# A change to a kernel

A Trainium2 kernel in raw Bass. Each change is traced through the code before it is run; then its result is given, and at the end why.

## The inputs

From the reference program:

~~~python
D_MODEL = 1024
BATCH = 1
SEQ = 2048
DEPTH = 2
GRID_W = 64
CTX_LEN = 256
D_MIX = 1024
FOUR_GROUPS = 4
FOUR_DIM = 64
D_FOUR = FOUR_GROUPS * FOUR_DIM
NA_HEADS = 6
NA_HEAD_DIM = 64
D_NA = NA_HEADS * NA_HEAD_DIM
NA_KH = 8
NA_KW = 16
GLA_HEADS = 4
GLA_DK = 48
GLA_DV = 96
D_GLA_K = GLA_HEADS * GLA_DK
D_GLA_V = GLA_HEADS * GLA_DV
GLA_RANK = 16
GLA_TAU = 16.0
GLA_CHUNK = 64
ROPE_BASE = 10000.0
EPS = 1e-6
IN_SIZES = (D_FOUR, D_FOUR, D_NA, D_NA, D_NA, D_NA, D_GLA_K, D_GLA_K, D_GLA_V, D_GLA_V, GLA_RANK, GLA_RANK)
D_IN = sum(IN_SIZES)
IN_SPLITS = tuple(int(s) for s in np.cumsum(IN_SIZES)[:-1])
_first_inputs = first_inputs
_narrow_inputs = first_inputs
DEPTH_2 = 1
N_HEADS = 8
HEAD_DIM = 64
ATTN_WIDTH = N_HEADS * HEAD_DIM
DILATIONS = ((128, 1), (512, 4), (2048, 16))
BLK = 128
ROPE_THETA = 10000.0
GMLP_GROUPS = 4
GMLP_WIDTH = D_MODEL // 2
GMLP_GROUP_DIM = GMLP_WIDTH // GMLP_GROUPS
CHUNK = 128
IN_COLS = 4 * ATTN_WIDTH + 3 * GMLP_WIDTH
def setup_inputs(seed=0):
    out = dict(first_inputs(seed))
    for name, value in second_inputs(seed + 1).items():
        if name != "x":
            out[name + "_2"] = value
    return out
def setup_inputs(seed=0):
    import zlib
    import numpy as np
    out = dict(_drawn_inputs(seed))
    spreads = {}
    factors = {'ctx': 3.016,
     'q_norm_2': 8.0,
     'k_norm_2': 8.0,
     'ln_v_g_2': 5.587,
     'ln_v_b_2': 6.109,
     'b_spatial_2': 2.918,
     'g_ple_2': 2.861,
     'b_ple_gate_2': 2.991}
    for name, (base, spread) in spreads.items():
        noise = np.random.default_rng([zlib.crc32(name.encode()), seed]).standard_normal(out[name].shape)
        drawn = base * np.exp(spread * noise) if base else spread * noise
        out[name] = __import__('jax').numpy.asarray(drawn.astype(out[name].dtype))
    for name, factor in factors.items():
        out[name] = (out[name] * factor).astype(out[name].dtype)
    return out
~~~

## The kernel

This version passes the check below. Parts that the changes do not touch are left out, as marked.

~~~python
import math
import numpy as np
import concourse.bass as bass
from concourse import mybir
from contextlib import contextmanager
F32 = mybir.dt.float32
F32R = mybir.dt.float32r
I32 = mybir.dt.int32
ALU = mybir.AluOpType
ACT = mybir.ActivationFunctionType
AX = mybir.AxisListType
D = 1024
KC = D // 128
LX, LC = 2048, 256
LT = LX + LC
NT = LT // 128
# ... lines 17 to 19 left out
D_FOUR, D_NA, D_GK, D_GV = 256, 384, 192, 384
NA_H, NA_D = 6, 64
GRID = 64
ROWS = LX // GRID
KH, KW = 8, 16
GH, GDK, GDV, RANK, CH = 4, 48, 96, 16, 64
NCH = LT // CH
CM = 12
TM = 1024 + D_NA + D_GV
# ... lines 29 to 35 left out
class Phase:
    def __init__(self, nc, name):
        self.nc, self.name = nc, name
    def sb(self, name, shape, dt=F32):
        return self.nc.alloc_sbuf_tensor(f"{self.name}_{name}", list(shape), dt)
    def ps(self, name, shape=(128, 512)):
        return self.nc.alloc_psum_tensor(f"{self.name}_{name}", list(shape), F32)
    def sem(self, name):
        return self.nc.alloc_semaphore(f"{self.name}_{name}")
# ... lines 45 to 85 left out
def ada_phase(nc, io, keep, tokens):
    with phase(nc, "ada") as P:
# ... lines 88 to 96 left out
        c_in, b_in, c_ok, rows_ok, cols_ok, mm_ok = [P.sem(s) for s in ("c_in", "b_in", "c_ok", "rows_ok", "cols_ok", "mm_ok")]
# ... lines 98 to 143 left out
                    nc.vector.tensor_tensor(keep["scale"][:, :, s], tp[:, 16 + s:32:2], nw[:, :], ALU.mult)
# ... lines 145 to 149 left out
def decay_sums(io, hh, d):
    flat = io["branch"].rearrange("a t c -> (a t c)")
    return flat[0:4 * 128 * LT].rearrange("(x p t) -> x p t", p=128, t=LT)[2 * hh + d, :, :]
class Rotation:
    def __init__(self, P, nc, io, tables, chunks):
        self.nc, self.io, self.chunks = nc, io, chunks
# ... lines 156 to 179 left out
    def dve(self, dve, n, a, z):
        nc, r = self.nc, self.at[n]
        t = self.bank[r % 2]
        if r == 0:
            dve.wait_ge(self.table_in, 32)
        dve.wait_ge(self.rot_mm, r + 1)
        if n in self.rank:
            dve.wait_ge(self.rank_out[self.rank[n] % 2], 32 * (self.rank[n] // 2 + 1))
        nc.vector.tensor_tensor(z[:, :], z[:, :], self.cs[:, a:a + 512], ALU.mult)
        nc.vector.tensor_tensor(t[:, :], t[:, :], self.sn[:, a:a + 512], ALU.mult)
        dve.drain()
        nc.vector.tensor_tensor(z[:, :], z[:, :], t[:, :], ALU.add).then_inc(self.rot_ok, 1)
class Modulation:
    def __init__(self, P, nc, io, keep, area):
        self.nc, self.io, self.keep = nc, io, keep
# ... lines 195 to 204 left out
        self.bc = P.sb("mbc", [128, 2 * KC])
        self.nw = P.sb("mnw", [128, KC])
        self.sums = P.ps("msums", (128, 1024))
        self.cols, self.rows = self.sums[:, 0:512], self.sums[:, 512:1024]
        self.w_in = [P.sem(f"mw_in{j}") for j in range(3)]
        (self.w_used, self.one_ok, self.b_in, self.col_in, self.acc_ok, self.red_mm, self.row_ok, self.g_out) = [P.sem(n) for n in (
            "mw_used", "mone_ok", "mb_in", "mcol_in", "macc_ok", "mred_mm", "mrow_ok", "mg_out")]
    def pool(self, pool):
        io, D2 = self.io, 2 * D
# ... lines 214 to 276 left out
    def row(self, dve, j):
# ... lines 278 to 285 left out
    def dve(self, dve, n):
        j, p = (n - self.start) // self.period, (n - self.start) % self.period
        if p == 1 and 1 <= j <= self.NG:
            self.row(dve, j - 1)
        if 0 <= j < len(self.chunks) and p >= 1:
            for k in range(3 * p - 3, min(3 * p, KC)):
                self.step(dve, j, k)
    def columns(self, dve):
        nc, bc = self.nc, self.bc
# ... lines 295 to 299 left out
            nc.vector.tensor_tensor(self.keep["scale"][:, :, s], self.cols[:, 16 + s:32:2], bc[:, KC:2 * KC], ALU.add)
        dve.drain()
        for s in range(2):
            nc.vector.scalar_tensor_tensor(self.keep["scale"][:, :, s], self.keep["scale"][:, :, s], 1.0, self.nw[:, :], ALU.add, ALU.mult)
def norm_transpose(P, nc, src, hT, ident, eps, groups, scale_of, shift_of, ahead=None, normed=False):
# ... lines 305 to 318 left out
    rows = lambda g, n: src(g).rearrange("(t p) d -> p t d", p=128)[:, 4 * (g % 4):4 * (g % 4) + n, :]
    with nc.Block() as block:
# ... lines 321 to 336 left out
        def act_evac(act, g):
            n = groups[g]
            for k in range(1, KC, 2):
                act.wait_ge(tp_ok, KC * g + k + 1)
                lo_taken(act, g, k)
                act.activation(tm[k % 4][:, 0:128 * n], tp[k % 4][:, 0:128 * n], ACT.Identity,
                               scale=scale_of(k, g), bias=shift_of(k, g))
# ... lines 344 to 346 left out
        def _(act):
            for g, n in enumerate(groups):
# ... lines 349 to 355 left out
                act.activation(ss[:, g % 2, 4:4 + n], ss[:, g % 2, 0:n], ACT.Sqrt,
                               scale=1.0 / D, bias=eps[:, 0:1]).then_inc(ss_ok, 1)
# ... lines 358 to 412 left out
def norm_project_cm(P, nc, tokens, hT, ident, scale_of, shift_of, normed, ahead, w, dst, ends, area, rotation, mod=None):
# ... lines 414 to 417 left out
    first, last_use = [u[0] for u in used], [u[-1] for u in used]
# ... lines 419 to 434 left out
    with nc.Block() as block:
        @block.sync
        def _(sp):
            def rows(h):
# ... lines 439 to 626 left out
class DecaySums:
    def __init__(self, P, nc, l, io, tiles):
        self.nc, self.l, self.io = nc, l, io
# ... lines 630 to 635 left out
    def place(self, u):
        a = 512 * (u // 4)
        return u // 2 % 2, u % 2, a, min(512, LT - a)
# ... lines 639 to 645 left out
        l, io = self.l, self.io
        self.ranks(sp, 0)
        for hh in range(2):
# ... lines 649 to 651 left out
    def store(self, sp, u):
        hh, d, a, w = self.place(u)
        sp.wait_ge(self.b_ok, u + 1)
        sp.dma_start(decay_sums(self.io, hh, d)[:, a:a + w], self.g[:, 0:w]).then_inc(self.b_out, 16)
# ... lines 656 to 669 left out
    def act(self, act, u):
        hh, d, a, w = self.place(u)
        g, s = self.g[:, 0:w], self.s[:, 0:w]
        act.wait_ge(self.g_mm, u // 4 + 1)
        if u:
            act.wait_ge(self.b_out, 16 * u)
        act.activation(g, self.bank[u % 4][:, 0:w], ACT.Identity, bias=self.ba[:, 2 * d + hh:2 * d + hh + 1]).then_inc(self.g_ev, 1)
        act.drain()
        act.activation(s, g, ACT.Abs)
        act.drain()
        act.activation(s, s, ACT.Exp, scale=-1.0)
        act.drain()
        act.activation(s, s, ACT.Ln, bias=1.0).then_inc(self.ln_ok, 1)
    def dve(self, dve, u):
        hh, d, a, w = self.place(u)
        g, s, nc = self.g[:, 0:w], self.s[:, 0:w], self.nc
        dve.wait_ge(self.ln_ok, u + 1)
        nc.vector.scalar_tensor_tensor(s, g, 0.0, s, ALU.min, ALU.subtract)
        dve.drain()
        if d == 0:
            nc.vector.tensor_tensor_scan(g, self.start[:, 0:w], s, 0.0, ALU.mult, ALU.add).then_inc(self.b_ok, 1)
        else:
            nc.vector.tensor_tensor_scan(g[:, ::-1], self.start[:, 0:w], s[:, ::-1], 0.0, ALU.mult, ALU.add).then_inc(self.b_ok, 1)
    def finished(self, sp):
        sp.wait_ge(self.b_out, 16 * 20)
def project_tm(P, nc, hT, first, w, dst, widths, funcs, tiles, heads=None, spatial=None, decays=None):
# ... lines 696 to 812 left out
class Neighbourhood:
    def __init__(self, P, last):
        self.last = last
# ... lines 816 to 821 left out
        self.q_in, self.k_in, self.pad_ok, self.pad_in, self.pad_out, self.t_in, self.z_ok = [P.sem(s) for s in (
# ... lines 823 to 829 left out
    def load_tokens(self, eng, io):
        eng.dma_start(self.q[:, :, :], io["zcm"][2:5, :, 0:LX if self.last else LT].rearrange("c p t -> p c t")).then_inc(self.q_in, 16)
        eng.dma_start(self.kk[:, :, :], io["zcm"][5:8, :, :].rearrange("c p t -> p c t")).then_inc(self.k_in, 16)
# ... lines 833 to 843 left out
    def scale(self, nc, pool):
        pool.wait_ge(self.z_ok, 1)
        pool.wait_ge(self.q_in, 16)
        for c in range(3):
            nc.gpsimd.tensor_scalar(self.q[:, c, :], self.q[:, c, :], NA_D ** -0.5, None, ALU.mult)
    def bias(self, nc, dve):
# ... lines 850 to 861 left out
def fourier_phase(nc, l, io, keep, na):
    with phase(nc, f"four{l}") as P:
# ... lines 864 to 874 left out
        fx_in, w_in, d1_in, d2_in, w2_mm, w2_ok, ab_mm, ab_dve, ab_act, y_mm, y_ev, o_mm, o_ev = [P.sem(s) for s in (
# ... lines 876 to 884 left out
        with nc.Block() as block:
            @block.sync
            def _(sp):
                sp.dma_start(dch[:, :, :, :], io["dft_ch"]).then_inc(w_in, 16)
                sp.dma_start(wf[:, :, :], io["w_four"][l:l + 1, :, :, :].rearrange("a p k n -> p (a k) n")).then_inc(w_in, 16)
                sp.dma_start(fx[:, :, 0:LF], io["zcm"][0:2, :, 0:LF].rearrange("c p t -> p c t")).then_inc(fx_in, 16)
# ... lines 891 to 921 left out
            def _(pe):
# ... lines 923 to 950 left out
                for n in range(NO):
# ... lines 952 to 964 left out
                    last.then_inc(o_mm, 1)
            @block.vector
            def _(dve):
# ... lines 968 to 974 left out
                for n in range(NO):
                    dve.wait_ge(o_mm, n + 1)
# ... lines 977 to 989 left out
def neighbourhood_phase(nc, l, io, keep, na, pre):
    with phase(nc, f"na{l}") as P:
# ... lines 992 to 1002 left out
        (v_in, s_mm, m_ok, e_ok, ta_mm, tb_mm, ta_ev, tb_ev, pv_mm, ot_ev, back_mm, pz_ok, o_ev) = [P.sem(s) for s in (
            "v_in", "s_mm", "m_ok", "e_ok", "ta_mm", "tb_mm", "ta_ev", "tb_ev", "pv_mm", "ot_ev", "back_mm", "pz_ok", "o_ev")]
# ... lines 1005 to 1010 left out
        for i in range(0 if na.last else LC // 128):
            tiles.append((LX + 128 * i, 0, 0, 0, False))
        units = [(i, h) for i in range(len(tiles)) for h in range(NA_H)]
# ... lines 1014 to 1019 stand in the diff
            out = [(0, j, 128, j * 128, w0 // 2 + j) for j in range(wl // 128)]
            out += [(1, j, 128, wl + j * 128, NX + j) for j in range(2)]
# ... lines 1022 to 1024 left out
        with nc.Block() as block:
            @block.sync
            def _(sp):
                sp.dma_start(v[:, :, :], io["ztm"][:, 1024:1024 + D_NA].rearrange("(t p) c -> p t c", p=128)).then_inc(v_in, 16)
# ... lines 1029 to 1036 left out
            def _(pe):
# ... lines 1038 to 1084 left out
                pe.wait_ge(na.k_in, 16)
                score_pair(0)
                for p in range(NP + 2):
# ... lines 1088 to 1093 left out
                    if p == 1:
                        pe.wait_ge(v_in, 16)
# ... lines 1096 to 1101 left out
            def _(dve):
                def softmax_max(n):
# ... lines 1104 to 1114 left out
                    if nr:
                        bias = t2[:, h, b0:b0 + nr, :].rearrange("p r c -> p (r c)")
# ... lines 1117 to 1130 left out
                def out(i):
                    dve.wait_ge(back_mm, NPT * (i + 1))
                    dve.wait_ge(e_ok, NA_H * (i + 1))
# ... lines 1134 to 1137 left out
                    nc.vector.tensor_tensor(o[i % 2][:, :].rearrange("p (h d) -> p h d", d=64),
                                            ops[:, 0:D_NA].rearrange("p (h d) -> p h d", d=64),
                                            rd[:, i % 2, :, None].to_broadcast([128, NA_H, 64]), ALU.mult).then_inc(o_ev, 1)
# ... lines 1141 to 1146 stand in the diff
                    if n + 2 < NU:
# ... lines 1148 to 1153 stand in the diff
            def _(act):
                def exps(n):
                    i, h = units[n]
# ... lines 1157 to 1161 left out
                    act.activation(s_sb[n % 3][:, 0:w], s_sb[n % 3][:, 0:w], ACT.Exp, scale=-1.0, bias=m[:, 1:2],
# ... lines 1163 to 1166 left out
                        act.wait_ge(back_mm, p - 1)
                    act.activation(ot[p % 2][:, :], otp[:, 0:128], ACT.Copy).then_inc(ot_ev, 1)
                exps(0)
# ... lines 1170 to 1175 stand in the diff
                    if n >= 4:
                        act.wait_ge(pv_mm, n // 2 - 1)
                    ks = key_tiles(units[n][0])
# ... lines 1179 to 1183 left out
def gla_phase(nc, l, io, keep, wo, pre):
    last_layer = l == DEPTH - 1
    NO = NX if last_layer else NT
    LQ = LX if last_layer else LT
    fwd = list(range(LX // CH, NCH)) + list(range(LX // CH))
    order = [fwd, list(range(NCH - 1, LX // CH - 1, -1)) + list(range(LX // CH - 1, -1, -1))]
# ... lines 1190 to 1205 stand in the diff
        o = [P.sb(f"o{j}", [128, 2 * GDV]) for j in range(2)]
        bank = [P.ps(f"bank{n}") for n in range(8)]
        aps = [[bank[2 * j + h] for h in range(2)] for j in range(2)]
# ... lines 1209 to 1212 left out
        batches = [range(s0, min(s0 + UB, NCH - 1)) for s0 in range(0, NCH - 1, UB)]
        NB = len(batches)
        NS = NCH - 1
        tiles = [n for j in range(NX // 2) for n in (NX // 2 - 1 - j, NX // 2 + j)]
        tiles = (list(range(NX, NT)) if NO == NT else []) + tiles
# ... lines 1218 to 1241 stand in the diff
                        sp.wait_ge(m["o_ok"], NO)
                        wo.load(sp, l, io)
                    sp.wait_ge(m["o_ok"], g + 1)
# ... lines 1245 to 1249 left out
            def _(pe):
                def keys_back(hh, d):
                    pe.wait_ge(m["kte_ok"], 2 * hh + d + 1)
                    for g in range(KG):
                        j = KG * d + g
                        if j >= (2 if hh else 4):
                            pe.wait_ge(m["kt_ev"], 2 * KG * hh + j - (1 if hh else 3))
                        elif hh:
                            pe.wait_ge(m["s_ok"], NS)
                        for t in group(g):
                            last = nc.tensor.transpose(back_bank(hh, j)[:, (t - 4 * g) * 128:(t - 4 * g + 1) * 128],
                                                       ke[hh][d][:, t * 128:(t + 1) * 128], keep["ident"][:, :])
                        last.then_inc(m["kt_mm"], 1)
# ... lines 1263 to 1269 stand in the diff
                        pe.wait_ge(m["o_ok"], NO)
                    if i == 4:
                        pe.wait_ge(m["s_ok"], NS * hh + batches[0][-1] + 1)
                    elif i > 4:
                        pe.wait_ge(m["s_ok"], NS * hh + batches[i - 1][-1] + 1)
                    for s in batches[i]:
                        for d in range(2):
                            c = order[d][s]
                            p0 = 64 * (c % 2)
                            for h in range(2):
                                last = nc.tensor.matmul(ups[i][c % 2][64 * h:64 * h + 64, (s - batches[i][0]) * GDV:(s - batches[i][0] + 1) * GDV],
                                                        kt[d][p0:p0 + 64, c // 2, 64 * h:64 * h + 64],
                                                        v[p0:p0 + 64, c // 2, (2 * hh + h) * GDV:(2 * hh + h + 1) * GDV], start=True, stop=True)
                    last.then_inc(m["u_mm"], 1)
                def products(g):
                    hh, n = g // NO, tiles[g % NO]
                    if g % NO < 2:
                        pe.wait_ge(m["s_ok"], NS * hh + batches[1 + g % NO][-1] + 1)
                    if g >= 2:
                        pe.wait_ge(m["a_ok"], g - 1)
# ... lines 1290 to 1297 left out
                    last.then_inc(m["a_mm"], 1)
                def outputs(g):
                    hh, n = g // NO, tiles[g % NO]
                    pe.wait_ge(m["a_ok"], g + 1)
                    pe.wait_ge(m["s_ok"], NS * hh + max(steps_needed(n), batches[3][-1] + 1))
                    if g >= 1:
                        pe.wait_ge(m["o_ok"], g)
# ... lines 1305 to 1308 left out
                    for d in range(2):
                        for x in range(2):
                            for h in range(2):
                                cc = h ^ x
                                c = 2 * n + cc
                                last = nc.tensor.matmul(ops[h][64 * cc:64 * cc + 64, 0:GDV],
                                                        qd[hh][d][64 * h:64 * h + 64, c * 64:(c + 1) * 64],
                                                        S[64 * h:64 * h + 64, d, c, :], start=False, stop=(d == 1),
                                                        skip_group_check=True)
                    last.then_inc(m["o_mm"], 1)
                keys_back(0, 0)
                keys_back(0, 1)
# ... lines 1321 to 1327 stand in the diff
                            products(hh * NO + n + 1)
                        if hh == 0 and n == 6:
                            keys_back(1, 0)
                        elif hh == 0 and n == 8:
                            keys_back(1, 1)
                        outputs(hh * NO + n)
                        if n < 2:
# ... lines 1335 to 1360 stand in the diff
                        for d in range(2):
                            c, nx = order[d][s], order[d][s + 1]
                            nc.vector.scalar_tensor_tensor(S[:, d, nx, :], S[:, d, c, :], eb[:, hh, d, c:c + 1],
                                                           ups[i][c % 2][:, (s - batches[i][0]) * GDV:(s - batches[i][0] + 1) * GDV],
                                                           ALU.mult, ALU.add)
                        dve.drain().then_inc(m["s_ok"], 1)
                def masked(g):
                    dve.wait_ge(m["a_mm"], g + 1)
                    if g >= 2:
                        dve.wait_ge(m["o_mm"], g - 1)
                    for h in range(2):
                        nc.vector.copy_predicated(at[:, h, :, :].rearrange("p a b -> p (a b)"),
                                                  mask[:, :, :].rearrange("p b c -> p (b c)"), aps[g % 2][h][:, 0:2 * CH])
                    dve.drain()
                    for cc in range(2):
                        r = slice(64 * cc, 64 * cc + 64)
# ... lines 1377 to 1390 stand in the diff
                        chain(hh, i)
                    for n in range(NO):
                        masked(hh * NO + n)
# ... lines 1394 to 1408 stand in the diff
                    act.activation(qd[hh][d][:, 0:LQ], qd[hh][d][:, 0:LQ], ACT.Exp, scale=1.0 / 16, bias=ls[:, 0:1]).then_inc(m["exp_q"], 1)
                def keys_out(hh, d):
                    for g in range(KG):
                        j = KG * d + g
                        act.wait_ge(m["kt_mm"], 2 * KG * hh + j + 1)
                        n = len(group(g))
                        act.activation(kt[d][:, 4 * g:4 * g + n, :],
                                       back_bank(hh, j)[:, 0:128 * n].rearrange("p (a b) -> p a b", b=128), ACT.Copy).then_inc(m["kt_ev"], 1)
                def values_out(g):
                    act.wait_ge(m["o_mm"], g + 1)
                    if g >= 2:
                        act.wait_ge(o_out[g % 2], 16 * (g // 2))
# ... lines 1421 to 1432 stand in the diff
                    exp_queries(1, d)
                for n in range(NO):
                    if n == 6:
                        keys_out(1, 0)
                    elif n == 8:
                        keys_out(1, 1)
                    values_out(n)
# ... lines 1440 to 1465 stand in the diff
        for k in range(KC):
            sp.dma_start(self.raw[k], io["w_out"][l:l + 1, k * 128:(k + 1) * 128, :].rearrange("a p n -> p (a n)")).then_inc(self.raw_in[k], 16)
def normed_rows(io, t):
    return io["z2"][t * 128:(t + 1) * 128, D:2 * D] if t < NX else io["z2"][(t - NX) * 128:(t - NX + 1) * 128, 2 * D:3 * D]
def out_phase(nc, l, io, keep, wo):
    NO = NX if l == DEPTH - 1 else NT
# ... lines 1472 to 1476 left out
    with phase(nc, f"out{l}") as P:
# ... lines 1478 to 1505 left out
        with nc.Block() as block:
            @block.sync
            def _(sp):
                for t in range(NO):
                    rows = slice(t * 128, (t + 1) * 128)
# ... lines 1511 to 1513 left out
                    sp.dma_start(mx[t % 2][:, :], io["mix"][rows, :]).then_inc(ld[t % 2], 16)
                    sp.dma_start(gt[t % 2][:, :], io["ztm"][rows, 0:D]).then_inc(ld[t % 2], 16)
# ... lines 1516 to 1519 left out
                    if t == 0:
                        for h in range(GH):
                            sp.dma_start(gw[:, h, :], io["gla_norm_w"][l:l + 1, :].to_broadcast([128, GDV])).then_inc(gw_in, 16)
# ... lines 1523 to 1543 left out
            def _(dve):
                def mixed(t):
# ... lines 1546 to 1553 left out
                    if t == 0:
                        dve.wait_ge(gw_in, 16 * GH)
# ... lines 1556 to 1625 left out
            def _(act):
                def root(t):
                    act.wait_ge(ss_ok, t + 1)
                    act.activation(ss[:, t % 2, 1, :], ss[:, t % 2, 0, :], ACT.Sqrt, scale=1.0 / GDV, bias=keep["eps"][:, 0:1]).then_inc(sr_ok, 1)
                def rms(t):
# ... lines 1631 to 1635 left out
                    act.activation(ns[:, t % 2, 1:2], ns[:, t % 2, 0:1], ACT.Sqrt, scale=1.0 / D, bias=keep["eps"][:, 0:1]).then_inc(rms_ok, 1)
                def squared(t):
# ... lines 1638 to 1640 left out
                    act.activation(nb[:, t % 2, 1:2], nb[:, t % 2, 0:1], ACT.Sqrt, scale=1.0 / D, bias=keep["eps"][:, 0:1]).then_inc(sq_ok, 1)
                def scaled(t):
# ... lines 1643 to 1645 left out
                    act.activation(xn[t % 2][:, :], x[t % NXB][:, :], ACT.Identity, scale=nb[:, t % 2, 1:2]).then_inc(xn_ok, 1)
# ... lines 1647 to 1695 left out
class HeadNormRope:
    def __init__(self, P, nc, io, keep):
        self.nc, self.io, self.keep = nc, io, keep
# ... lines 1699 to 1714 left out
        io = self.io
# ... lines 1716 to 1738 left out
        for w, (turn, add) in enumerate(((0.25, math.pi / 2), (0.0, 0.0))):
# ... lines 1740 to 1759 left out
    def act(self, act, u, bank):
        j = u % 2
        if u >= 2:
            act.wait_ge(self.ss_ok, u - 1)
        act.activation(self.sq[j][:, :, :].rearrange("p h d -> p (h d)"), bank[:, :], ACT.Square).then_inc(self.sq_ok, 1)
        act.wait_ge(self.ss_ok, u + 1)
        act.activation(self.ss[:, j, 1, :], self.ss[:, j, 0, :], ACT.Sqrt, scale=1.0 / HD,
                       bias=self.keep["eps"][:, 0:1]).then_inc(self.sr_ok, 1)
    def dve(self, dve, u, bank, out, bank_read, stored, stores):
        nc, j = self.nc, u % 2
        x, t, w = self.x[j], u % NX, u // NX
        y = out[:, :].rearrange("p (h d) -> p h d", d=HD)
        dve.wait_ge(self.sq_ok, u + 1)
        if u >= 2:
            dve.wait_ge(self.y_pool, u - 1)
        nc.vector.tensor_tensor(x[:, :, :], bank[:, :].rearrange("p (h d) -> p h d", d=HD),
                                self.wqk[:, w, None, :].to_broadcast([128, HB, HD]), ALU.mult).then_inc(bank_read, 1)
        nc.vector.tensor_reduce(self.ss[:, j, 0, :], self.sq[j][:, :, :], AX.X, ALU.add).then_inc(self.ss_ok, 1)
        dve.wait_ge(self.sr_ok, u + 1)
        nc.vector.reciprocal(self.ss[:, j, 1, :], self.ss[:, j, 1, :])
        dve.drain()
        nc.vector.tensor_tensor(x[:, :, :], x[:, :, :], self.ss[:, j, 1, :, None].to_broadcast([128, HB, HD]), ALU.mult)
        dve.drain().then_inc(self.n_ok, 1)
        c = self.sc[:, 0, t, None, :].to_broadcast([128, HB, 32])
        s = self.sc[:, 1, t, None, :].to_broadcast([128, HB, 32])
        nc.vector.tensor_tensor(self.pr[:, 0, :, :], x[:, :, 0:32], c, ALU.mult)
        nc.vector.tensor_tensor(self.pr[:, 1, :, :], x[:, :, 32:64], s, ALU.mult)
        dve.drain()
        dve.wait_ge(stored, stores)
        nc.vector.tensor_tensor(y[:, :, 0:32], self.pr[:, 0, :, :], self.pr[:, 1, :, :], ALU.subtract).then_inc(self.y_dve, 1)
        dve.drain()
# ... lines 1791 to 1805 left out
class SpatialNorm:
    def __init__(self, P, nc, io, keep):
        self.nc, self.io, self.keep = nc, io, keep
# ... lines 1809 to 1815 left out
    def act(self, act, t):
        mv = self.mv[:, t % 2, :]
        act.wait_ge(self.sd_ok, t + 1)
        act.activation(mv[:, 2:3], mv[:, 1:2], ACT.Sqrt, bias=self.keep["eps"][:, 0:1]).then_inc(self.sr_ok, 1)
    def dve(self, dve, t, v, ev, n):
        vec, mv = self.nc.vector, self.mv[:, t % 2, :]
        dve.wait_ge(ev, n)
        if t == 0:
            dve.wait_ge(self.cst_in, 32)
        vec.bn_stats(self.bn[:, :], v[:, :])
        dve.drain()
        vec.bn_aggr(mv[:, 0:2], self.bn[:, :])
        dve.drain().then_inc(self.sd_ok, 1)
        dve.wait_ge(self.sr_ok, t + 1)
        vec.reciprocal(mv[:, 3:4], mv[:, 2:3])
        dve.drain()
        vec.tensor_scalar(v[:, :], v[:, :], mv[:, 0:1], mv[:, 3:4], ALU.subtract, ALU.mult)
        dve.drain()
        vec.tensor_tensor(v[:, :], v[:, :], self.g[:, :], ALU.mult)
        dve.drain()
        vec.tensor_tensor(v[:, :], v[:, :], self.b[:, :], ALU.add).then_inc(self.v_ok, 1)
    def finished(self, sp, t):
        sp.wait_ge(self.v_ok, t + 1)
class FinalWeights:
    def __init__(self, P):
        self.wo = Split(P.sb, "wo", [128, KC, D])
# ... lines 1842 to 1848 left out
        self.rows = P.sb("rows", [128, KC + 2, D])
        self.rows_in = [P.sem(f"rows_in{k}") for k in range(KC + 2)]
        self.ss = P.sb("hss", [128, 2, NX])
    def load_gate(self, sp, io, k):
        src = io["w_ple_gate"][k * 128:(k + 1) * 128, :] if k < KC else io["w_ple_proj"][(k - KC) * 128:(k - KC + 1) * 128, :]
        sp.dma_start(self.rows[:, k, :], src).then_inc(self.rows_in[k], 16)
# ... lines 1855 to 1859 left out
def branch_phase(nc, io, keep, fw):
# ... lines 1861 to 1869 left out
    with phase(nc, "br") as P:
# ... lines 1871 to 1881 left out
        S = [[P.ps(f"S{h}{j}") for j in range(2)] for h in range(2)]
# ... lines 1883 to 1891 left out
        def rows(n):
# ... lines 1893 to 1900 left out
        def queries(h, p, n):
            _, r, c, b = blocks[n]
            return qT[64 * h:64 * h + 64, p, c + r * 128 * b:c + r * (128 * (b + 1) - 1) + 1:r]
        def keys(h, p, n, b0):
# ... lines 1905 to 1907 left out
        with nc.Block() as block:
# ... lines 1909 to 2055 left out
            def _(act):
# ... lines 2057 to 2064 left out
                def exps(s):
# ... lines 2066 to 2068 left out
                    for a in range(2):
                        for h in range(2):
                            c = 512 + 4 * (s % 2) + 2 * a + h
                            last = act.activation(s_sb[s % 2][:, a, h, c0:256], s_sb[s % 2][:, a, h, c0:256], ACT.Exp, scale=-1.0,
                                                  bias=o[n % 3][:, c:c + 1], accum_out=o[n % 3][:, c + 8:c + 9])
# ... lines 2074 to 2093 left out
def mixed_phase(nc, io, keep, fw):
    with phase(nc, "mo") as P:
        wo = fw.wo
# ... lines 2097 to 2109 left out
        (cst_in, wsT_mm, wsT_ok, ed_ok, ex_ok, sg_mm, sg_ev, mx_ok, t_mm, hi_act, t_ev, o_mm, h_ok, sq_ok) = [P.sem(n) for n in (
            "cst_in", "wsT_mm", "wsT_ok", "ed_ok", "ex_ok", "sg_mm", "sg_ev", "mx_ok", "t_mm", "hi_act", "t_ev", "o_mm", "h_ok", "sq_ok")]
# ... lines 2112 to 2116 left out
        rows = lambda t: slice(t * 128, (t + 1) * 128)
        with nc.Block() as block:
            @block.sync
            def _(sp):
                def load(t):
# ... lines 2122 to 2124 left out
                    sp.dma_start(ob[t % 3][:, :, :], io["branch"][:, rows(t), :].rearrange("b p c -> p b c")).then_inc(ldo[t % 3], 16)
# ... lines 2126 to 2136 left out
            def _(pool):
                def load_h(t):
                    if t >= 3:
                        pool.wait_ge(sto[t % 3], 16 * (t // 3))
                    pool.dma_start(h[t % 3][:, :], io["xres"][rows(t), :]).then_inc(ldh[t % 3], 16)
                for t in range(3):
                    load_h(t)
                for t in range(NX):
                    pool.wait_ge(h_ok, t + 1)
                    pool.wait_ge(sq_ok, t + 1)
                    pool.dma_start(io["xres"][rows(t), :], h[t % 3][:, :]).then_inc(sto[t % 3], 16)
# ... lines 2148 to 2152 left out
            def _(pe):
# ... lines 2154 to 2169 left out
                def project(t):
# ... lines 2171 to 2176 left out
                    last.then_inc(o_mm, 1)
# ... lines 2178 to 2192 left out
            def _(dve):
# ... lines 2194 to 2231 left out
                def take(t):
                    dve.wait_ge(t_mm, t + 1)
                    if t >= 2:
                        dve.wait_ge(o_mm, t - 1)
# ... lines 2236 to 2242 left out
                def residual(t):
                    dve.wait_ge(o_mm, t + 1)
# ... lines 2245 to 2264 left out
            def _(act):
                def weights(u):
                    act.wait_ge(ed_ok, u + 1)
                    act.activation(sm[:, 2, :, :], sm[:, 1, :, :], ACT.Exp).then_inc(ex_ok, 1)
                def take(t):
                    act.wait_ge(t_mm, t + 1)
                    if t >= 2:
                        act.wait_ge(o_mm, t - 1)
# ... lines 2273 to 2289 left out
def last_phase(nc, io, keep, fw):
    with phase(nc, "fin") as P:
# ... lines 2292 to 2311 left out
        rows = lambda t: slice(t * 128, (t + 1) * 128)
        part = lambda k, i: (hi(k)[:, i * 512:(i + 1) * 512], lo(k)[:, i * 512:(i + 1) * 512])
        with nc.Block() as block:
            @block.sync
            def _(sp):
                def load(t):
                    if t >= 4:
                        sp.wait_ge(out[t % 4], 16 * (t // 4))
                    sp.dma_start(h[t % 4][:, :], io["xres"][rows(t), :]).then_inc(ldh[t % 4], 16)
                    if t >= 2:
                        sp.wait_ge(p_mm, t - 1)
                    sp.dma_start(pl[t % 2][:, :], io["p2"][rows(t), :]).then_inc(ldp[t % 2], 16)
# ... lines 2324 to 2328 left out
            def _(pool):
                for k in range(1, KC + 2, 2):
                    pool.wait_ge(w_hi, k + 1)
                    nc.gpsimd.tensor_tensor(lo(k), fw.rows[:, k, :], hi(k).bitcast(F32), ALU.subtract).then_inc(w_pool, 1)
                for t in range(NX):
                    pool.wait_ge(out_ok, t + 1)
                    pool.dma_start(io["out"][0, rows(t), :], h[t % 4][:, :]).then_inc(out[t % 4], 16)
# ... lines 2336 to 2374 left out
            def _(dve):
# ... lines 2376 to 2419 left out
                for k in range(0, KC + 2, 2):
                    dve.wait_ge(w_hi, k + 1)
                    vec.tensor_tensor(lo(k), fw.rows[:, k, :], hi(k).bitcast(F32), ALU.subtract).then_inc(w_dve, 1)
# ... lines 2423 to 2432 left out
            def _(act):
# ... lines 2434 to 2445 left out
                def halves(ks):
                    for k in ks:
                        act.wait_ge(fw.rows_in[k], 16)
                        act.activation(hi(k), fw.rows[:, k, :], ACT.Copy).then_inc(w_hi, 1)
                act.activation(fw.ss[:, 1, :], fw.ss[:, 0, :], ACT.Sqrt, scale=1.0 / D, bias=keep["eps"][:, 0:1]).then_inc(rs_ok, 1)
# ... lines 2451 to 2458 left out
def second_block(nc, io, keep):
    with nc.cleanup_on_exit():
# ... lines 2461 to 2470 left out
        with phase(nc, "tw2") as W:
            first = FirstChunk(W, io["w_in2"][order[0], :, :, :], 512)
# ... lines 2473 to 2487 left out
def first_layer(nc, l, io, keep):
    last = l == DEPTH - 1
    xin = (lambda g: io["x"] if g < 4 else io["ctx"]) if l == 0 else (lambda g: io["z2"][0:LX, D:2 * D] if g < 4 else io["z2"][0:LC, 2 * D:3 * D])
    with phase(nc, f"tw{l}") as W:
        first = FirstChunk(W, io["w_gate"][l * 2, :, :, :], 512)
# ... lines 2493 to 2496 left out
        with nc.cleanup_on_exit():
            hT = Split(nc.alloc_sbuf_tensor, f"hT_{l}", [128, KC, LT])
            with phase(nc, f"cm{l}") as P:
                order = [0, 1, 8, 9, 10, 11, 2, 3, 4, 5, 6, 7]
                ends = [LX if last and c in (0, 1, 2, 3, 4, 9) else LT for c in order]
                late = P.sb("area", [128, 3584])
                norm_project_cm(P, nc, tokens, hT, keep["ident"],
                                lambda k, g: keep["scale"][:, k, g // 4:g // 4 + 1],
                                lambda k, g: keep["shift"][:, k, g // 4:g // 4 + 1], l > 0, first.load,
                                lambda c: io["w_cm"][l * CM + order[c], :, :, :], lambda c, a, b: io["zcm"][order[c], :, a:b], ends, [area, late],
                                Rotation(P, nc, io, area, (2, 3, 4, 5)), None if last else Modulation(P, nc, io, keep, late))
            with phase(nc, f"tm{l}") as P:
                tiles = [NX if last else NT] * 2 + [NT] * 2
                project_tm(P, nc, hT, first, lambda c: io["w_gate" if c < 2 else "w_val"][l * 2 + c % 2, :, :, :],
                           lambda c, t: io["ztm"][t * 128:(t + 1) * 128, (c * 512 if c < 2 else 256 + c * 384):(c * 512 + 512 if c < 2 else 640 + c * 384)],
                           [512, 512, 384, 384], [ACT.Silu] * 2 + [ACT.Copy] * 2, tiles, decays=DecaySums(P, nc, l, io, tiles))
    with phase(nc, f"pre{l}") as Q:
        pre = LinearInputs(Q, nc)
# ... lines 2515 to 2521 stand in the diff
            gla_phase(nc, l, io, keep, wo, pre)
            out_phase(nc, l, io, keep, wo)
def program(nc, io):
    keep = {
        "ident": nc.alloc_sbuf_tensor("ident", [128, 128], F32),
        "eps": nc.alloc_sbuf_tensor("eps", [128, 1], F32),
        "cs": nc.alloc_sbuf_tensor("cs", [128, KC, 2], F32),
        "shift": nc.alloc_sbuf_tensor("shift", [128, KC, 2], F32),
        "scale": nc.alloc_sbuf_tensor("scale", [128, KC, 2], F32),
# ... lines 2531 to 2588 left out
def shape_tables():
# ... lines 2590 to 2609 left out
    rows, cols = (pos // GRID).astype(f4), (pos % GRID).astype(f4)
# ... lines 2611 to 2636 left out
    io = {n: nc.dram_tensor(f"in_{n}", v.shape, mybir.dt.from_np(v.dtype), kind="ExternalInput").ap()
          for n, v in arrays.items()}
# ... lines 2639 to 2641 left out
        io[n] = nc.dram_tensor(f"scr_{n}", s, F32, kind="ExternalOutput" if n in debug else "Internal").ap()
# ... lines 2643 to 2652 left out
~~~

## The check

Each version is built for the chip and then run in the instruction-level simulator with its race detector on. The run must end, and the outputs must be finite and agree with the reference within bounds. A version can fail by a data race, a semaphore race, a deadlock, NaN or inf, wrong values, a read of memory that it has not written, or a refusal by the build. The simulator fills memory that was never written with NaN and refuses most reads of bytes that still belong to an earlier tile.

## Change 1, to the kernel above

~~~diff
--- before.py
+++ after.py
@@ -1014,6 +1014,7 @@
         NU = len(units)
         NP = NU // 2
         NPT = NA_H // 2
+        first = 4 * NA_H
         def key_tiles(i):
             _, w0, nr, _, _ = tiles[i]
             wl = nr * GRID
@@ -1141,6 +1142,7 @@
                 for j in range(2):
                     last = nc.vector.memset(pt[j][64:128, :, 6, :], 0.0)
                 last.then_inc(pz_ok, 1)
+                nc.vector.memset(pre.ls[:, :], math.log(GDK ** -0.5)).then_inc(pre.ls_ok, 1)
                 softmax_max(0)
                 softmax_max(1)
                 for n in range(NU + 4):
@@ -1148,6 +1150,8 @@
                         softmax_max(n + 2)
                     if n < NU:
                         probs_out(n)
+                    if 0 <= n - first - 2 < len(pre.pieces):
+                        pre.dve(dve, n - first - 2)
                     if n >= NA_H and (n - 4) % NA_H == NA_H - 1:
                         out((n - 4) // NA_H)
             @block.scalar
@@ -1170,6 +1174,8 @@
                 for n in range(NU):
                     if n + 1 < NU:
                         exps(n + 1)
+                    if 0 <= n - first < len(pre.pieces):
+                        pre.act(act, n - first)
                     if n % 2 and n >= 2:
                         values_out(n // 2 - 1)
                     act.wait_ge(tb_mm, n + 1)
@@ -1190,16 +1196,14 @@
     KG = (NT + 3) // 4
     with phase(nc, f"gla{l}") as P:
         mask = P.sb("mask", [128, 2, CH], I32)
-        ls = P.sb("ls", [128, 1])
-        q = [P.sb(f"q{j}", [128, LT]) for j in range(2)]
-        pre.beside(P)
-        k = [pre.k, P.sb("k1", [128, LT])]
-        v = pre.v
-        qd = [pre.sums, [P.sb(f"qd1{d}", [128, LT]) for d in range(2)]]
-        kd = [wo.buf[2:4], [P.sb(f"kd1{d}", [128, LT]) for d in range(2)]]
+        ls = pre.ls
+        q, k = P.sb("q", [128, LT]), P.sb("k", [128, LT])
+        v = P.sb("v", [128, NT, GH * GDV])
+        qd = [pre.rows[0:2], [P.sb(f"qd1{d}", [128, LT]) for d in range(2)]]
+        kd = [pre.rows[2:4], [P.sb(f"kd1{d}", [128, LT]) for d in range(2)]]
         kt = [P.sb(f"kt{d}", [128, NT, 128]) for d in range(2)]
         ke = [kd[1], [P.sb(f"ke{d}", [128, LT]) for d in range(2)]]
-        eb = P.sb("eb", [128, 2, 2, NCH])
+        eb = pre.eb
         S = P.sb("S", [128, 2, NCH, GDV])
         at = P.sb("at", [128, 2, 2, CH])
         asum = [P.sb(f"asum{j}", [128, 2, 128]) for j in range(2)]
@@ -1218,24 +1222,24 @@
         def steps_needed(n):
             return max(order[0].index(2 * n + 1), order[1].index(2 * n))
         names = ("cst_in",
-                 "ls_ok", "exp_q", "exp_k", "qd_ok", "kte_ok", "kt_mm", "kt_ev", "u_mm", "s_ok", "a_mm", "a_ok", "o_mm", "o_ok")
+                 "exp_q", "exp_k", "qd_ok", "kte_ok", "kt_mm", "kt_ev", "u_mm", "s_ok", "a_mm", "a_ok", "o_mm", "o_ok")
         m = {n: P.sem(n) for n in names}
-        b_in = [pre.sums_in, [P.sem(f"b1{d}_in") for d in range(2)]]
-        q_in, k_in = [P.sem(f"q{hh}_in") for hh in range(2)], [pre.keys_in, P.sem("k1_in")]
+        b_in = [P.sem(f"b{d}_in") for d in range(2)]
+        q_in, k_in, v_in = P.sem("q_in"), P.sem("k_in"), P.sem("v_in")
         o_out = [P.sem(f"o_out{j}") for j in range(2)]
         def group(g):
             return range(4 * g, min(4 * g + 4, NT))
         with nc.Block() as block:
             @block.sync
             def _(sp):
-                sp.dma_start(q[0][:, 0:LQ], io["zcm"][8, :, 0:LQ]).then_inc(q_in[0], 16)
+                sp.dma_start(v[:, :, :], io["ztm"][:, 1024 + D_NA:TM].rearrange("(t p) c -> p t c", p=128)).then_inc(v_in, 16)
                 for cc in range(2):
                     sp.dma_start(mask[64 * cc:64 * cc + 64, :, :],
                                  io["gla_mask"][64 * cc:64 * cc + 64, :, 64 * cc:64 * cc + 64]).then_inc(m["cst_in"], 16)
-                sp.dma_start(qd[1][0][:, :], decay_sums(io, 1, 0)).then_inc(b_in[1][0], 16)
-                sp.dma_start(k[1][:, :], io["zcm"][11, :, :]).then_inc(k_in[1], 16)
-                sp.dma_start(qd[1][1][:, :], decay_sums(io, 1, 1)).then_inc(b_in[1][1], 16)
-                sp.dma_start(q[1][:, 0:LQ], io["zcm"][9, :, 0:LQ]).then_inc(q_in[1], 16)
+                sp.dma_start(qd[1][0][:, :], decay_sums(io, 1, 0)).then_inc(b_in[0], 16)
+                sp.dma_start(k[:, :], io["zcm"][11, :, :]).then_inc(k_in, 16)
+                sp.dma_start(qd[1][1][:, :], decay_sums(io, 1, 1)).then_inc(b_in[1], 16)
+                sp.dma_start(q[:, 0:LQ], io["zcm"][9, :, 0:LQ]).then_inc(q_in, 16)
                 for g in range(2 * NO):
                     hh, n = g // NO, tiles[g % NO]
                     if g == NO:
@@ -1263,7 +1267,7 @@
                 def states(hh, i):
                     if i == 0:
                         pe.wait_ge(m["kt_ev"], KG * 2 * (hh + 1))
-                        pe.wait_ge(pre.values_in, 16)
+                        pe.wait_ge(v_in, 16)
                     if hh and i == 1:
                         pe.wait_ge(m["a_ok"], NO)
                     if hh and i == 3:
@@ -1321,7 +1325,8 @@
                 for hh in range(2):
                     for i in range(5):
                         states(hh, i)
-                    pe.wait_ge(m["qd_ok"], 2 * (hh + 1))
+                    if hh:
+                        pe.wait_ge(m["qd_ok"], 2)
                     products(hh * NO)
                     for n in range(NO):
                         if n + 1 < NO:
@@ -1335,26 +1340,26 @@
                             states(hh, 5 + n)
             @block.vector
             def _(dve):
-                def keys_decayed(hh, d):
-                    dve.wait_ge(m["exp_k"], 2 * hh + d + 1)
-                    dve.wait_ge(k_in[hh], 16)
-                    nc.vector.tensor_tensor(kd[hh][d][:, :], k[hh][:, :], kd[hh][d][:, :], ALU.mult)
+                def keys_decayed(d):
+                    dve.wait_ge(m["exp_k"], d + 1)
+                    dve.wait_ge(k_in, 16)
+                    nc.vector.tensor_tensor(kd[1][d][:, :], k[:, :], kd[1][d][:, :], ALU.mult)
                     dve.drain()
                 def keys_to_end(hh, d):
                     nc.vector.tensor_tensor(ke[hh][d][:, :].rearrange("p (c t) -> p c t", t=CH),
                                             kd[hh][d][:, :].rearrange("p (c t) -> p c t", t=CH),
                                             eb[:, hh, d, :, None].to_broadcast([128, NCH, CH]), ALU.mult).then_inc(m["kte_ok"], 1)
-                def queries_decayed(hh, d):
-                    dve.wait_ge(m["exp_q"], 2 * hh + d + 1)
-                    dve.wait_ge(q_in[hh], 16)
-                    nc.vector.tensor_tensor(qd[hh][d][:, 0:LQ], q[hh][:, 0:LQ], qd[hh][d][:, 0:LQ], ALU.mult).then_inc(m["qd_ok"], 1)
-                def prepare(hh, n):
+                def queries_decayed(d):
+                    dve.wait_ge(m["exp_q"], d + 1)
+                    dve.wait_ge(q_in, 16)
+                    nc.vector.tensor_tensor(qd[1][d][:, 0:LQ], q[:, 0:LQ], qd[1][d][:, 0:LQ], ALU.mult).then_inc(m["qd_ok"], 1)
+                def prepare(n):
                     if n in (0, 2):
-                        keys_decayed(hh, n // 2)
+                        keys_decayed(n // 2)
                     elif n in (1, 3):
-                        keys_to_end(hh, n // 2)
+                        keys_to_end(1, n // 2)
                     elif n in (4, 5):
-                        queries_decayed(hh, n - 4)
+                        queries_decayed(n - 4)
                 def chain(hh, i):
                     dve.wait_ge(m["u_mm"], hh * NB + i + 1)
                     for s in batches[i]:
@@ -1377,14 +1382,13 @@
                         last = nc.vector.tensor_tensor(asum[g % 2][r, :, r], at[r, :, 0, :], at[r, :, 1, :], ALU.add)
                     last.then_inc(m["a_ok"], 1)
                     dve.drain()
-                nc.vector.memset(ls[:, :], math.log(GDK ** -0.5)).then_inc(m["ls_ok"], 1)
+                for d in range(2):
+                    keys_to_end(0, d)
                 nc.vector.memset(at[:, :, :, :], 0.0)
                 for j in range(2):
                     nc.vector.memset(asum[j][:, :, :], 0.0)
                 for d in range(2):
                     nc.vector.memset(S[:, d, order[d][0], :], 0.0)
-                for n in range(6):
-                    prepare(0, n)
                 dve.wait_ge(m["cst_in"], 32)
                 for hh in range(2):
                     for i in range(4):
@@ -1394,15 +1398,14 @@
                         if n < 3:
                             chain(hh, 4 + n)
                         elif hh == 0:
-                            prepare(1, n - 3)
+                            prepare(n - 3)
             @block.scalar
             def _(act):
                 def exp_keys(hh, d):
-                    act.wait_ge(b_in[hh][d], 16)
+                    act.wait_ge(b_in[d], 16)
                     bc = qd[hh][d][:, :].rearrange("p (c t) -> p c t", t=CH)
                     act.activation(eb[:, hh, d, :], bc[:, :, CH - 1] if d == 0 else bc[:, :, 0], ACT.Exp, scale=1.0 / 16)
-                    if hh:
-                        act.wait_ge(m["kt_mm"], KG * (d + 1))
+                    act.wait_ge(m["kt_mm"], KG * (d + 1))
                     act.activation(kd[hh][d][:, :], qd[hh][d][:, :], ACT.Exp, scale=-1.0 / 16).then_inc(m["exp_k"], 1)
                 def exp_queries(hh, d):
                     act.drain()
@@ -1421,12 +1424,7 @@
                     for h in range(2):
                         last = act.activation(o[g % 2][:, h * GDV:(h + 1) * GDV], ops[h][:, 0:GDV], ACT.Copy)
                     last.then_inc(m["o_ok"], 1)
-                act.wait_ge(m["ls_ok"], 1)
-                exp_keys(0, 0)
-                exp_keys(0, 1)
-                exp_queries(0, 0)
                 keys_out(0, 0)
-                exp_queries(0, 1)
                 keys_out(0, 1)
                 for d in range(2):
                     exp_keys(1, d)
@@ -1440,26 +1438,53 @@
                 for n in range(NO):
                     values_out(NO + n)
 class LinearInputs:
+    W = 256
     def __init__(self, P, nc):
+        self.nc = nc
         self.sums_in = [P.sem(f"sums{d}_in") for d in range(2)]
-        self.keys_in, self.values_in = P.sem("keys_in"), P.sem("values_in")
-        self.nc = nc
-    def place(self, P):
-        self.sums = self.behind(P, "sums")
-        self.k, self.v = self.beside(P)
-    def behind(self, P, name):
-        return [self.nc.alloc_sbuf_tensor(f"{P.name}_{name}{d}", [128, LT], F32, side="right") for d in range(2)]
-    def beside(self, P):
-        return (self.nc.alloc_sbuf_tensor(f"{P.name}_k0", [128, LT], F32, side="right"),
-                self.nc.alloc_sbuf_tensor(f"{P.name}_v", [128, NT, GH * GDV], F32, side="right"))
+        self.keys_in, self.queries_in, self.exp_ok, self.ls_ok = P.sem("keys_in"), P.sem("queries_in"), P.sem("exp_ok"), P.sem("ls_ok")
+    def place(self, P, LQ):
+        self.LQ = LQ
+        self.rows, self.eb, self.ls = self.behind(P)
+        self.k, self.q = [self.nc.alloc_sbuf_tensor(f"{P.name}_{n}0", [128, LT], F32, side="right") for n in "kq"]
+        self.pieces = []
+        for d in range(2):
+            self.pieces += [("ends", d, 0)] + [("keys", d, a) for a in range(0, LT, self.W)] + [("queries", d, a) for a in range(0, LQ, self.W)]
+    def behind(self, P):
+        right = lambda n, shape: self.nc.alloc_sbuf_tensor(f"{P.name}_{n}", shape, F32, side="right")
+        return [right(f"row{j}", [128, LT]) for j in range(4)], right("eb", [128, 2, 2, NCH]), right("ls", [128, 1])
     def load(self, sp, io):
-        sp.dma_start(self.sums[0][:, :], decay_sums(io, 0, 0)).then_inc(self.sums_in[0], 16)
+        sp.dma_start(self.rows[0][:, :], decay_sums(io, 0, 0)).then_inc(self.sums_in[0], 16)
         sp.dma_start(self.k[:, :], io["zcm"][10, :, :]).then_inc(self.keys_in, 16)
-        sp.dma_start(self.sums[1][:, :], decay_sums(io, 0, 1)).then_inc(self.sums_in[1], 16)
-        sp.dma_start(self.v[:, :, :], io["ztm"][:, 1024 + D_NA:TM].rearrange("(t p) c -> p t c", p=128)).then_inc(self.values_in, 16)
+        sp.dma_start(self.rows[1][:, :], decay_sums(io, 0, 1)).then_inc(self.sums_in[1], 16)
+        sp.dma_start(self.q[:, 0:self.LQ], io["zcm"][8, :, 0:self.LQ]).then_inc(self.queries_in, 16)
+    def act(self, act, j):
+        what, d, a = self.pieces[j]
+        b, e = self.rows[d], self.rows[2 + d]
+        if what == "ends":
+            act.wait_ge(self.sums_in[d], 16)
+            act.wait_ge(self.ls_ok, 1)
+            bc = b[:, :].rearrange("p (c t) -> p c t", t=CH)
+            act.activation(self.eb[:, 0, d, :], bc[:, :, CH - 1] if d == 0 else bc[:, :, 0], ACT.Exp, scale=1.0 / 16)
+            act.drain().then_inc(self.exp_ok, 1)
+        elif what == "keys":
+            act.activation(e[:, a:a + self.W], b[:, a:a + self.W], ACT.Exp, scale=-1.0 / 16)
+            act.drain().then_inc(self.exp_ok, 1)
+        else:
+            act.activation(b[:, a:a + self.W], b[:, a:a + self.W], ACT.Exp, scale=1.0 / 16, bias=self.ls[:, 0:1]).then_inc(self.exp_ok, 1)
+    def dve(self, dve, j):
+        what, d, a = self.pieces[j]
+        if what == "ends":
+            return
+        if j == 1:
+            dve.wait_ge(self.keys_in, 16)
+            dve.wait_ge(self.queries_in, 16)
+        dve.wait_ge(self.exp_ok, j + 1)
+        x, y = (self.rows[2 + d], self.k) if what == "keys" else (self.rows[d], self.q)
+        self.nc.vector.tensor_tensor(x[:, a:a + self.W], y[:, a:a + self.W], x[:, a:a + self.W], ALU.mult)
 class OutputWeights:
     def __init__(self, P, pre):
-        self.buf = pre.behind(P, "buf") + [P.sb(f"buf{j}", [128, LT]) for j in (2, 3)]
+        self.buf = pre.behind(P)[0]
         self.raw = [self.buf[k // 2][:, (k % 2) * D:(k % 2 + 1) * D] for k in range(KC)]
         self.raw_in = [P.sem(f"raw_in{k}") for k in range(KC)]
     def load(self, sp, l, io):
@@ -2515,7 +2540,7 @@
         with phase(nc, f"nain{l}") as P:
             na = Neighbourhood(P, last)
             fourier_phase(nc, l, io, keep, na)
-            pre.place(P)
+            pre.place(P, LX if last else LT)
             neighbourhood_phase(nc, l, io, keep, na, pre)
         with phase(nc, f"wo{l}") as P:
             wo = OutputWeights(P, pre)
~~~

### Trace

1. Hunks in order.
 - Neighbourhood: `first = 4 * NA_H` (24).
 - DVE there: memset of `pre.ls` with `ls_ok`, and `pre.dve` at n - 26.
 - ACT there: `pre.act` at n - 24.
 - gla allocations: single `q`, `k`, `v` on the left; `qd[0]`, `kd[0]` become `pre.rows`; `ls`, `eb` come from `pre`.
 - gla semaphores: `ls_ok` goes; `b_in`, `q_in`, `k_in` lose their head index; `v_in` is new.
 - gla sync: loads `v` and head pair 1 only.
 - gla PE: waits `v_in`; the `qd_ok` wait is kept only for hh = 1.
 - gla DVE: `keys_decayed`, `queries_decayed`, `prepare` serve head pair 1 only; `keys_to_end(0, d)` is called first; the `prepare(0, n)` loop is removed.
 - gla ACT: the exps of head pair 0 go; the `kt_mm` wait becomes unconditional.
 - `LinearInputs`: rows, eb, ls, k, q on the right, plus pieces.
 - `OutputWeights`: `buf` is four right-side rows.
 - `pre.place` takes a length.

2. Pieces. Per direction there is 1 "ends", 2304/256 = 9 "keys", and 9 "queries" (8 in the last layer), so 38 or 36 in all. ACT runs piece 0 at n = 24, piece 19 at n = 43 and piece 37 at n = 61. NU is 108 (18 tiles), or 96 (16 tiles) in the last layer, so all of them run. DVE runs piece j at n = j + 26, last at 63, inside `range(NU + 4)`. Key coverage is 0 to 2304 exactly, and query coverage equals LQ.

3. Could the two engines block each other? DVE piece j waits for `exp_ok` at j + 1. ACT issues that piece at n = j + 24, two trips earlier, after `tb_mm` of n = j + 23. That needs DVE's `probs_out` only up to about j + 24, which DVE issues before trip j + 26. `exps(n+1)` needs `softmax_max(n+1)`, issued by DVE at trip n - 1. No cycle is visible. The place of `pre.load` on sync is in omitted lines, so its order there cannot be checked.

4. Does each `exp_ok` value mean the data is there? "ends" and "keys" increment on `act.drain()`, and "queries" on the activation itself. Only ACT increments, in order, once per piece. DVE skips "ends" pieces, but `j + 1` counts them: piece 1 waits for 2. In-place query exps on `b` come after all key reads of `b`, each followed by a drain. At j = 1 DVE waits for both the k and q loads. `ls` is written with `ls_ok`, which ACT waits for in "ends". The pieces are ordered.

5. Do `pre.rows`, `eb` and `ls` survive into gla? `behind` allocates four rows, eb and ls first on the right in the nain phase and again, in the same order, in the wo phase. The old `sums` travelled the same way: same side, same order. k and q come after them and are not needed later. `wo.load` overwrites all four rows only after `m["o_ok"]` reaches NO, when head pair 0's `products` and `outputs` are done. `products(NO)`, issued ahead, uses `kd[1]` and `qd[1]`.

6. Space. Right side before: 18432 + 9216 + 27648 = 55296 bytes per partition. Now: 36864 + 576 + about 32 + 18432, about 55904. Growth is some 600 bytes and the rest of the phase is not printed, so the total cannot be formed. gla itself shrinks.

7. gla counts. `exp_k` is incremented for hh = 1 only and waited for as d + 1. `exp_q` is the same. `qd_ok` reaches 2 and is waited for as 2. `kte_ok` gets 1, 2 from `keys_to_end(0, d)` and 3, 4 from `prepare`, matching `2 * hh + d + 1`. `exp_keys(1, d)` overwrites `kd[1][d]`, which is `ke[0][d]`, after `kt_mm` reaches KG * (d + 1) = 5 or 10; those transposes read it. The loads of `b_in[d]`, `k_in`, `q_in` each have one increment of 16, and `v_in` is waited for before `states`.

8. The removed DVE block: what ordering went with it? The old setup ended with the memsets of `at`, `asum` and `S`, then `for n in range(6): prepare(0, n)`. In that loop `keys_decayed` runs `dve.drain()`, so the `S` memsets had drained before any chain. Now the stream is:
 `nc.vector.memset(S[:, d, order[d][0], :], 0.0)` for d = 0, 1;
 `dve.wait_ge(m["cst_in"], 32)`;
 `chain(0, 0)`: `dve.wait_ge(m["u_mm"], 1)`, then for s = 0, d = 0, `scalar_tensor_tensor(S[:, d, nx, :], S[:, d, c, :], ...)` with c = `order[0][0]` = 32.
 That reads S[:, 0, 32, :], which the memset wrote. The d = 1 instruction reads S[:, 1, 35, :], since `order[1]` starts at NCH - 1 = 35.

9. Does some wait cover the memsets indirectly? `cst_in` comes from two mask DMAs that wait on nothing from DVE. `u_mm` comes from PE's `states(0, 0)`, which waits for `kt_ev` (ACT, after `kt_mm`) and `v_in`. `kt_mm` waits for `kte_ok`, attached to `keys_to_end(0, d)`, which DVE issues before the memsets. So the newest DVE instruction known complete at `u_mm` is `keys_to_end(0, 1)`. The memsets carry no `then_inc`, and no drain stands between them and the read. The first drain in `chain` comes after both reads.

10. Is program order on DVE enough? The Trainium skill's VectorE page says the automatic pipeline flush does not make a same-engine read-after-write safe, and that a dependent read needs a semaphore; it reports one intervening DVE op as removing the measured staleness. For d = 0 the d = 1 memset intervenes, and on silicon the long `u_mm` wait probably hides the fault. Neither is a recorded ordering, and this kernel puts an explicit drain between dependent DVE pairs such as those in `Rotation.dve` and `SpatialNorm.dve`. An ordering checker has an unordered write and read of S here, on every schedule, in layer 0 already.

11. Other setup writes: `at` and `asum` are first used in `masked(0)`, after the drains in `chain`. `keys_to_end(0, d)` reads rows and eb written before the neighbourhood block ended. PE's `products(0)`, without its `qd_ok` wait, reads rows finished in that same earlier block. These places hold.

12. Weighing. The certain fault is the lost drain between the `S` memsets and the first `scalar_tensor_tensor` of `chain(0, 0)`. The values would likely be right in time order, so a race report is the expected first failure. Possible but unsupported: a space refusal from 600 bytes, or a hang from a late `pre.load`. The forecast is a data race on `S` in the first gla phase.

Verdict before the run: it fails with a data race (chance of passing: 8 in 100).

### Result

The version failed with a data race.

~~~text
RaceCondition: Single-core race (core 0)
READ(gla0_S) without proper synchronization with prior op WRITE(gla0_S) which is DVE instruction #871, but this READ is only synchronized with DVE instructions through #867.
Prior Instruction I-12054 : DVE Memset out=[dt.float32@gla0_S_set+3072:[[6912, 128], [1, 96]]] mode=Const constant=0 
Current Instruction I-12058 : DVE TensorScalarPtr wait:S[gla0_u_mm]>=1 out=[dt.float32@gla0_S_set+3168:[[6912, 128], [1, 96]]] in=[dt.float32@gla0_S_set+3072:[[6912, 128], [1, 96]], dt.float32@nain0_eb_set+32:[[144, 128], [1, 1]], dt.float32@gla0_bank6_set:[[512, 128], [1, 96]]] op0=AluOpType.mult reverse0=False op1=AluOpType.add reverse1=False apply_transpose=False is_tensor_scalar_addr=False is_scalar_tensor_tensor=True is_tensor_tensor_scan=False negate_second_output=False 
~~~

## Trying a fix

Step 8, with step 9, found this fault: offset 3072 is 32 * 96, the d = 0 slot of `S`. Memset #871 has only four DVE instructions between it and the start of this phase's DVE stream that step 9 traced; #867 is `keys_to_end(0, 1)`.

~~~diff
--- before.py
+++ after.py
@@ -1390,4 +1390,5 @@
                 for d in range(2):
                     nc.vector.memset(S[:, d, order[d][0], :], 0.0)
+                dve.drain()
                 dve.wait_ge(m["cst_in"], 32)
                 for hh in range(2):
~~~

One `dve.drain()` after both `S` memsets completes them, with those of `at` and `asum`, before `chain(0, 0)` reads either direction, in both layers. It waits on no semaphore and changes no count or space total. The remaining risk is a second fault later in gla or in the last layer, likely in block boundaries or aliased rows whose lines are left out. The printed waits there appear complete, so a pass is expected. Chance of passing: 88 in 100.

The patched version passed the check.

The run confirms that one `dve.drain()` after the memsets ends the report with no second fault; it was not run on a chip. The patch cures the fault and keeps the change; `chain(0, 0)` now starts only once those memsets have completed. The cause says "only four DVE instructions" lead up to #871, but five do: two `keys_to_end`, the `at` memset and two `asum` memsets. The forecast's block boundaries and aliased rows rest on left-out lines.

## Why change 1 failed

By the Trainium skill's VectorE page, a same-engine read-after-write needs an ordering that program order does not give. Before the change, `keys_decayed` drained after the memsets, and the later `kte_ok` increments carried that order too. The page also measured one intervening DVE op removing the staleness, and the d = 1 memset intervenes here, so harm on a chip is not settled.

The trace in hindsight. The forecast was right, and steps 8 and 9 decided it. One side remark is false: step 5 calls `products(NO)` "issued ahead". The look-ahead is guarded by `if n + 1 < NO`, and PE issues `products(NO)` only after `states(1, 3)` has waited for `m["o_ok"]` to reach NO. The forecast does not rest on it. Step 10's "probably hides the fault" is a guess about silicon that no run shows. Step 3 left the place of `pre.load` open, step 6 could not form the space total, and step 5 leaned on the left-out body of `products`. The patched version keeps all of that code and passed, so the result settles those doubts for this check.

To carry over. When a change removes or moves a setup block on VectorE, look for the drains and increments inside it that also completed unrelated earlier writes, and check that each such write is still completed before its first reader, on the same engine or another.
